# A change to a kernel

A Trainium2 kernel in raw Bass. Each change is traced through the code before it is run; then its result is given, and at the end why.

## The inputs

From the reference program:

~~~python
D_MODEL = 1024
BATCH = 1
SEQ = 128
DEPTH = 2
DEC_BATCH = 1
DEC_SEQ = 512
PAST_LEN = 128
GRID_W = 64
ROPE_BASE = 10000.0
NORM_EPS = 1e-6
Q_BLOCK = 128
F_GROUPS = 4
F_CH = 64
D_FOURIER = F_GROUPS * F_CH
DIFF_HEADS = 4
DIFF_DH = 64
D_DIFF = DIFF_HEADS * 2 * DIFF_DH
MLA_HEADS = 4
MLA_Q_RANK = 256
MLA_KV_RANK = 128
MLA_NOPE = 64
MLA_ROPE = 32
MLA_V = 64
D_MLA = MLA_HEADS * MLA_V
D_MIX = D_FOURIER + D_DIFF + D_MLA
IN_SPLITS = (D_FOURIER, D_DIFF, D_DIFF, D_DIFF, MLA_Q_RANK, MLA_KV_RANK, MLA_ROPE)
IN_COLS = sum(IN_SPLITS)
IN_OFFSETS = tuple(int(o) for o in np.cumsum(IN_SPLITS)[:-1])
N_EXPERTS = 16
EC_CAPACITY_FACTOR = 2
EXPERT_FF = 1024
N_MOD = 6
kernel_name = 'hybrid_fourier_diffattn_mla_ec_dit_step'
_drawn_inputs = setup_inputs
def setup_inputs(seed: int = 0) -> dict:
    key = jax.random.key(seed)
    ks = jax.random.split(key, 26)
    f32 = jnp.float32
    nrm = lambda k, shape, s=1.0: (jax.random.normal(k, shape, f32) * s)
    return {
        'x_prompt': nrm(ks[0], (BATCH, SEQ, D_MODEL)),
        'x_sample': nrm(ks[1], (DEC_BATCH, DEC_SEQ, D_MODEL)),
        'cache_diff_k': nrm(ks[2], (DEC_BATCH, DEPTH, PAST_LEN, DIFF_HEADS, 2 * DIFF_DH)),
        'cache_diff_v': nrm(ks[3], (DEC_BATCH, DEPTH, PAST_LEN, DIFF_HEADS, 2 * DIFF_DH)),
        'cache_mla_ckv': nrm(ks[4], (DEC_BATCH, DEPTH, PAST_LEN, MLA_KV_RANK)),
        'cache_mla_kpe': nrm(ks[5], (DEC_BATCH, DEPTH, PAST_LEN, MLA_ROPE)),
        'c': nrm(ks[6], (DEC_BATCH, D_MODEL)),
        'c_ctx': nrm(ks[7], (D_MODEL,)),
        'w_ada': nrm(ks[8], (DEPTH, D_MODEL, N_MOD * D_MODEL), 0.5 * D_MODEL ** -0.5),
        'b_ada': nrm(ks[9], (DEPTH, N_MOD * D_MODEL), 0.02),
        'g_attn': 1.0 + nrm(ks[10], (DEPTH, D_MODEL), 0.1),
        'g_ffn': 1.0 + nrm(ks[11], (DEPTH, D_MODEL), 0.1),
        'w_in': nrm(ks[12], (DEPTH, D_MODEL, IN_COLS), D_MODEL ** -0.5),
        'w_four': nrm(ks[13], (DEPTH, F_GROUPS, F_CH, F_CH), F_CH ** -0.5),
        'diff_lambda': nrm(ks[14], (DEPTH, 4, DIFF_DH), 0.1),
        'g_subln': 1.0 + nrm(ks[15], (DEPTH, 2 * DIFF_DH), 0.1),
        'g_mla_q': 1.0 + nrm(ks[16], (DEPTH, MLA_Q_RANK), 0.1),
        'w_mla_uq': nrm(ks[17], (DEPTH, MLA_Q_RANK, MLA_HEADS * (MLA_NOPE + MLA_ROPE)), MLA_Q_RANK ** -0.5),
        'g_mla_kv': 1.0 + nrm(ks[18], (DEPTH, MLA_KV_RANK), 0.1),
        'w_mla_ukv': nrm(ks[19], (DEPTH, MLA_KV_RANK, MLA_HEADS * (MLA_NOPE + MLA_V)), MLA_KV_RANK ** -0.5),
        'w_out': nrm(ks[20], (DEPTH, D_MIX, D_MODEL), D_MIX ** -0.5),
        'w_router': nrm(ks[21], (DEPTH, D_MODEL, N_EXPERTS), D_MODEL ** -0.5),
        'w_e_gate': nrm(ks[22], (DEPTH, N_EXPERTS, D_MODEL, EXPERT_FF), D_MODEL ** -0.5),
        'w_e_up': nrm(ks[23], (DEPTH, N_EXPERTS, D_MODEL, EXPERT_FF), D_MODEL ** -0.5),
        'w_e_down': nrm(ks[24], (DEPTH, N_EXPERTS, EXPERT_FF, D_MODEL), EXPERT_FF ** -0.5),
        'g_final': 1.0 + nrm(ks[25], (D_MODEL,), 0.1),
    }
def setup_inputs(seed=0):
    import zlib
    import numpy as np
    out = dict(_drawn_inputs(seed))
    spreads = {}
    factors = {'cache_mla_ckv': 7.161, 'cache_mla_kpe': 8.0, 'g_subln': 2.681, 'g_mla_q': 8.0}
    for name, (base, spread) in spreads.items():
        noise = np.random.default_rng([zlib.crc32(name.encode()), seed]).standard_normal(out[name].shape)
        drawn = base * np.exp(spread * noise) if base else spread * noise
        out[name] = jnp.asarray(drawn.astype(out[name].dtype))
    for name, factor in factors.items():
        out[name] = (out[name] * factor).astype(out[name].dtype)
    return out
~~~

## The kernel

This version passes the check below. Parts that the changes do not touch are left out, as marked.

~~~python
from contextlib import ExitStack
import numpy as np
import concourse.bass as bass
from concourse import mybir
F32 = mybir.dt.float32
F32R = mybir.dt.float32r
ALU = mybir.AluOpType
ACT = mybir.ActivationFunctionType
AX = mybir.AxisListType
P = 128
D = 1024
KD = D // P
DEPTH = 2
CTX, LAT, PAST = 128, 512, 128
TOK = CTX + LAT
NB = TOK // P
KEYS = LAT + PAST
GRID_W = 64
ROPE_BASE = 10000.0
EPS = 1e-6
HEADS = 4
DH = 64
NOPE, ROPE, VDIM = 64, 32, 64
QM = NOPE + ROPE
F_CH = 64
E_N = 16
PAIRS = E_N // 2
CAP = 2 * LAT // E_N
CAPX = 2 * CTX // E_N
SLOT_TOK = CAP + CAPX
N_MOD = 6
# ... lines 32 to 42 left out
K_ID, K_ROTD, K_ROTM = 0, 128, 256
K_ROPED = K_ROTM + QM
K_ROPEM = K_ROPED + 2 * LAT
# ... lines 46 to 54 left out
GROUPS_OF_PAIR = [(0, GATE, 0), (0, UP, 0), (0, GATE, 1), (0, UP, 1), (1, GATE, 0), (1, UP, 0), (1, GATE, 1), (1, UP, 1),
                  (0, DOWN, 0), (0, DOWN, 1), (1, DOWN, 0), (1, DOWN, 1)]
PIECES = 4
YE_AT = 5664
SPLIT_AT = 10144
ARENA = SPLIT_AT + 4 * KD * 2 * SLOT_TOK
XROW = 32
# ... lines 62 to 68 left out
    def __init__(self, sem, per, setup=0, step=1):
        self.sem, self.per, self.setup, self.step = sem, per, setup, step
    def at(self, turn, k):
        return turn * (self.per * self.step) + (self.setup + k) * self.step
def build(nc, a):
    ctx = ExitStack()
    with ctx:
        def sb(name, shape):
            return ctx.enter_context(nc.sbuf_tensor(name, shape, F32))
        def signal(name, per, setup=0, step=1):
            return Signal(ctx.enter_context(nc.semaphore(name)), per, setup, step)
        def reused(first, *later):
            for name, shape, dt in (first, *later):
                with nc.sbuf_tensor(name, shape, dt) as t:
                    yield t
        xT = sb("xT", [P, KD, TOK])
        consts = sb("consts", [P, K_W])
        ones = sb("ones", [P, P])
        scr = sb("scr", [P, 2, TOK])
        rstd, back = reused(("rstd", [P, TOK], F32), ("back", [P, LAT], F32R))
        ctx.enter_context(nc.sbuf_tensor("rstd_place", [P, TOK], F32))
        rope_a = sb("rope_a", [P, 2, LAT])
        vec_rows = sb("vec_rows", [N_VEC, P])
        vecT = sb("vecT", [P, N_VEC])
        mod = sb("mod", [P, N_MOD * KD, 2])
# ... lines 94 to 108 left out
        chanw = sb("chanw", [P, 2, 2, P])
        k_rows = sb("k_rows", [P, HEADS * P])
# ... lines 111 to 120 left out
        gates = sb("gates", [SLOT_TOK, 2])
        ring, ring_lo = reused(("ring", [P, RING, KD, 512], F32), ("ring_lo", [P, RING, KD, 512], F32R))
        ctx.enter_context(nc.sbuf_tensor("ring_place", [P, RING, KD, 512], F32))
        hT, w_hi = reused(("hT", [P, KD, TOK], F32), ("w_hi", [P, PIECES, 2, 512], F32R))
        ctx.enter_context(nc.sbuf_tensor("hT_place", [P, KD, TOK], F32))
        with nc.sbuf_tensor("arena", [P, ARENA], F32) as arena:
            pass
        ctx.enter_context(nc.sbuf_tensor("arena_front", [P, YE_AT], F32))
        ye_hi, yex, ye_lo = (ctx.enter_context(nc.sbuf_tensor(n, [P, D], F32R)) for n in ("ye_hi", "yex", "ye_lo"))
        backx = ctx.enter_context(nc.sbuf_tensor("backx", [P, CTX], F32R))
        ctx.enter_context(nc.sbuf_tensor("arena_middle", [P, SPLIT_AT - YE_AT - 3 * D - CTX], F32))
        xs_hi, xs_lo = (ctx.enter_context(nc.sbuf_tensor(n, [P, KD, 2, SLOT_TOK], F32R)) for n in ("xs_hi", "xs_lo"))
        hm_hi, hm_lo = (ctx.enter_context(nc.sbuf_tensor(n, [P, 2, KD, SLOT_TOK], F32R)) for n in ("hm_hi", "hm_lo"))
        def region(at, *dims):
            n = int(np.prod(dims))
            v = arena[:, at:at + n]
            if len(dims) == 2:
                v = v.rearrange("p (a b) -> p a b", a=dims[0])
            if len(dims) == 3:
                v = v.rearrange("p (a b c) -> p a b c", a=dims[0], b=dims[1])
            return v
        qT = region(0, HEADS, TOK)
        kT = region(2560, HEADS, CTX + KEYS)
        v_rows = region(5632, NB, HEADS * P)
        vm_rows = region(5632, NB + 1, HEADS * VDIM)
        ckvT = region(8192, CTX + KEYS)
        kpeT = region(8960, CTX + KEYS)
        y_mla = region(9728, 2, TOK)
        probs = region(11008, 2, 2, TOK)
        cqT = region(11008, 2, TOK)
        chan_rows = region(11008, NB, 2, 2 * P)
        probsT = region(13568, 2, NB, P)
        zfT = region(13568, 2, TOK)
        ckv_rows = region(14848, P)
        kpe_rows = region(14976, ROPE)
        dprod = region(15008, 2, DH)
        yT = hT
        h_rows = region(0, NB, D)
        pick = region(5120, 4, 2 * CAP)
        pickx = region(5632, 2 * CAPX)
        slot_rows = region(YE_AT, D)
        slotx_rows = rope_a[:, :, :].rearrange("p a b -> p (a b)")
        hm_rows = [scr[:, :, :].rearrange("p a b -> p (a b)")[:, 0:D], region(YE_AT + 2 * D, D)]
        aff = region(8864, TOK)
        sel = k_rows[0:E_N, 0:2 * CAP].rearrange("e (i c) -> e i c", i=2)
        selx = k_rows[0:E_N, 2 * CAP:2 * CAP + 4 * XROW].rearrange("e (a i c) -> e a i c", a=2, i=2)
        pos = region(9504, TOK)[0:E_N, :]
        work = region(7840, TOK)
        mask = region(5792, TOK)
        cond_rows = region(0, P)[0:3 * KD, :]
        cond_e = region(P, P)[0:2 * KD, :]
        x_rows = hT[:, :, :].rearrange("p a b -> p (a b)").rearrange("p (b d) -> p b d", b=NB)
        ident = consts[:, K_ID:K_ID + P]
        rot_diff = consts[:, K_ROTD:K_ROTD + P]
        rot_mla = consts[:, K_ROTM:K_ROTM + QM]
        cos_d, sin_d = consts[:, K_ROPED:K_ROPED + LAT], consts[:, K_ROPED + LAT:K_ROPED + 2 * LAT]
        cos_m, sin_m = consts[:, K_ROPEM:K_ROPEM + LAT], consts[:, K_ROPEM + LAT:K_ROPEM + 2 * LAT]
        iota = consts[:, K_IOTA:K_IOTA + CAP]
        eps = consts[:, K_EPS:K_EPS + 1]
        S = [ctx.enter_context(nc.psum_tensor(f"S{i}", [P, 1024], F32)) for i in range(2)]
        T = ctx.enter_context(nc.psum_tensor("T", [P, 1024], F32))
        U = ctx.enter_context(nc.psum_tensor("U", [P, 1024], F32))
        lat_bank = [T[:, 0:512], T[:, 512:1024]]
        ctx_bank = [U[:, 0:512], U[:, 512:1024]]
        sum_lat, sum_ctx = S[0][:, 0:512], S[0][:, 512:512 + CTX]
        rot_bank = S[1][:, 0:512]
        misc_bank = S[1][:, 512:1024]
# ... lines 188 to 219 left out
        mix_ps, mix_sb = signal("mix_ps", KD), signal("mix_sb", KD)
        outs_done = signal("outs_done", OUTS, 0, 16)
        lg_ps, lg_shift, lg_exp, aff_rows = (signal(n, 1) for n in ("lg_ps", "lg_shift", "lg_exp", "aff_rows"))
        aff_ps, pos_done, pr_ps = (signal(n, 1) for n in ("aff_ps", "pos_done", "pr_ps"))
        pr_sb = signal("pr_sb", 1, 1)
        hr_ps, hr_v, hr_a = signal("hr_ps", NB), signal("hr_v", NB), signal("hr_a", NB)
        pick_done, lg_rows, xg_rows = (signal(n, 1) for n in ("pick_done", "lat_rows_sb", "ctx_rows_sb"))
# ... lines 227 to 233 stand in the diff
        silu_done, hm_done = signal("silu_done", 4), signal("hm_done", 4)
        th_ps, hh_done, hl_done = signal("th_ps", 2), signal("hh_done", 2), signal("hl_done", 2)
        t_clear = signal("t_clear", 1)
        ye0_hi, ye0_lo = signal("ye0_hi", 2), signal("ye0_lo", 2)
        ye1_hi, rows_done = signal("ye1_hi", 2), signal("rows_done", 1)
        add_ps, add_sb = signal("add_ps", KD), signal("add_sb", KD, 1)
# ... lines 240 to 245 left out
        def _(sp):
# ... lines 247 to 253 left out
            with sp.Fori(0, DEPTH) as l:
# ... lines 255 to 267 left out
                def load(i, src, last_read):
# ... lines 269 to 271 left out
                    rows = src.rearrange("(k p) n -> p k n", p=P)
                    n = rows.shape[2]
                    sp.dma_start(ring[:, i % RING, :, 0:n], rows).then_inc(slot_in[i % RING].sem, 16)
# ... lines 275 to 285 left out
                def small_weights():
# ... lines 287 to 294 left out
                    for j in range(4):
                        half = (j % 2) * F_CH
# ... lines 297 to 310 left out
                def expert_piece(pair, j):
                    later, j = divmod(j, PAIR_CHUNKS)
                    i, matrix, half = GROUPS_OF_PAIR[j]
# ... lines 314 to 329 left out
        def _(g):
# ... lines 331 to 334 left out
            g.memset(pos_rows[:, :, E_N:E_N + 2], -1.0).then_inc(fill_done.sem, 1)
# ... lines 336 to 345 left out
        def _(pe):
# ... lines 347 to 349 left out
            pe.sem_inc(gr_ps.sem, RING)
            pe.sem_inc(piece_ps.sem, PIECES - 1)
# ... lines 352 to 359 left out
            pe.transpose(misc_bank[:, 0:3 * KD], cond_rows[:, :], ident[0:3 * KD, 0:3 * KD]).then_inc(cond_ps.sem, 1)
# ... lines 361 to 373 left out
            def wide_norm(l, which):
                for k in range(KD):
# ... lines 376 to 378 left out
                    pe.matmul(sum_ctx, ones[:, :], scr[:, k % 2, 0:CTX], **flags).then_inc(sq_used.sem, 1)
            with pe.Fori(0, DEPTH) as l:
                turn = l * (LAYER_CHUNKS // RING * 16)
                pe.wait_ge(vec_in.sem, vec_in.at(l + 1, 0))
                pe.transpose(misc_bank[:, 0:N_VEC], vec_rows[:, :], ident[0:N_VEC, 0:N_VEC]).then_inc(vec_ps.sem, 1)
# ... lines 384 to 421 left out
                for u, c0, m in ((0, 0, P), (1, P, P), (2, 2 * P, P), (3, C_END - C_CQ - QM, QM)):
                    lat, cx = unit_banks(u)
# ... lines 424 to 436 left out
                pe.transpose(misc_bank[0:QM, P:2 * P], cache_kpe[:, :], ident).then_inc(tr_ps.sem, 1)
# ... lines 438 to 443 left out
                for h in range(HEADS):
                    u = 4 + h
                    lat, cx = unit_banks(u)
# ... lines 447 to 452 left out
                for h in range(HEADS):
                    u = 8 + h
                    lat, _ = unit_banks(u)
# ... lines 456 to 471 left out
                pe.transpose(misc_bank[:, P:P + ROPE], kpeT[NOPE:QM, 0:P], ident[NOPE:QM, NOPE:QM]).then_inc(tr_ps.sem, 1)
# ... lines 473 to 475 left out
                def scores(it):
                    kind, h, b = ITS[it]
                    k0, nk = key_cols(b)
                    for comp, g in enumerate(groups(it)):
                        if g % GROUPS >= 2:
                            pe.wait_ge(exp_done.sem, exp_done.at(l, g - 1))
                        rows = slice(0, QM) if kind == "mla" else slice(comp * DH, (comp + 1) * DH)
# ... lines 483 to 497 left out
                def apply_probs(it):
# ... lines 499 to 504 left out
                    for j, kb in enumerate(blocks):
                        if kind == "mla":
                            half = (h % 2) * VDIM
# ... lines 508 to 526 left out
                for c, u0 in ((CH_Q, 12), (CH_K, 16)):
                    w = slot(turn, c)
                    for h in range(HEADS):
                        u = u0 + h
                        lat, cx = unit_banks(u)
# ... lines 532 to 546 left out
                for j in range(2):
                    lat, cx = unit_banks(20 + j)
# ... lines 549 to 575 left out
                for j in range(2):
                    lat, cx = S[0][:, 0:512], ctx_bank[1][:, 0:CTX]
                    if j == 0:
                        lat, cx = U[:, 0:512], S[0][:, 512:512 + CTX]
                    pe.wait_ge(fa_sb.sem, fa_sb.at(l, NB))
                    for part in range(2):
                        cols = slice(part * P, (part + 1) * P)
# ... lines 583 to 585 left out
                    for part in range(2):
                        cols = slice(part * P, (part + 1) * P)
# ... lines 588 to 601 left out
                for c in range(2):
                    w = slot(turn, CH_OUT + c)
                    for m in range(4):
                        n = 4 * c + m
                        if n >= 2:
                            pe.wait_ge(mix_sb.sem, mix_sb.at(l, n - 1))
# ... lines 608 to 611 left out
                pe.wait_ge(mix_sb.sem, mix_sb.at(l, KD))
# ... lines 613 to 634 left out
                for b in range(NB):
                    mm = pe.transpose(T[:, b * E_N:(b + 1) * E_N], pos[:, b * P:(b + 1) * P], ident[0:E_N, 0:E_N])
                mm.then_inc(pr_ps.sem, 1)
                def gather_lat(u):
                    pe.wait_ge(pick_done.sem, pick_done.at(u, 1))
                    for half in range(2):
                        for b in range(4):
                            mm = pe.matmul(U[:, half * 512:(half + 1) * 512], pick[:, b, :],
                                           h_rows[:, b + 1, half * 512:(half + 1) * 512], start=(b == 0), stop=(b == 3))
                    mm.then_inc(gl_ps.sem, 1)
                def gather_ctx(u):
                    pe.wait_ge(lg_rows.sem, lg_rows.at(u, 1))
                    for half in range(2):
                        mm = pe.matmul(U[0:2 * CAPX, half * 512:(half + 1) * 512], pickx[:, :],
                                       h_rows[:, 0, half * 512:(half + 1) * 512], start=True, stop=True)
                    mm.then_inc(gx_ps.sem, 1)
                def turn_lat(u):
                    pe.wait_ge(xg_rows.sem, xg_rows.at(u, 1))
                    for k in range(KD):
                        mm = pe.transpose(U[:, k * P:(k + 1) * P], slot_rows[:, k * P:(k + 1) * P], ident)
                    mm.then_inc(tl_ps.sem, 1)
                def turn_ctx(u):
                    n = 2 * CAPX
                    for k in range(KD):
                        mm = pe.transpose(S[0][:, k * n:(k + 1) * n], slotx_rows[0:n, k * P:(k + 1) * P], ident[0:n, 0:n])
                    mm.then_inc(tx_ps.sem, 1)
                u = l * (PAIRS + 1)
                pe.wait_ge(hr_v.sem, hr_v.at(l, NB))
                pe.wait_ge(hr_a.sem, hr_a.at(l, NB))
                gather_lat(u)
# ... lines 665 to 678 stand in the diff
                    def group(g, between={}):
                        i, matrix, half = GROUPS_OF_PAIR[g]
                        if matrix == DOWN:
                            out = T[0:SLOT_TOK, half * 512:(half + 1) * 512]
                        else:
                            out = S[half][0:SLOT_TOK, matrix * 512:(matrix + 1) * 512]
                        for piece in range(PIECES):
                            n = g * PIECES + piece
                            pe.wait_ge(lo_done.sem, lo_done.at(t, n + 1))
                            for kk in range(2):
                                k = 2 * piece + kk
                                x_hi = hm_hi[:, i, k, :] if matrix == DOWN else xs_hi[:, k, i, :]
                                x_lo = hm_lo[:, i, k, :] if matrix == DOWN else xs_lo[:, k, i, :]
                                w_low = ring_lo[:, g % RING, k, :]
                                pe.matmul(out, x_lo, w_hi[:, piece, kk, :], start=(k == 0), stop=False)
                                pe.matmul(out, x_hi, w_hi[:, piece, kk, :], start=False, stop=False)
# ... lines 695 to 701 stand in the diff
                            c0 = (j // 4) * 512 + (j % 4) * SLOT_TOK
# ... lines 703 to 710 stand in the diff
                        for b in range(4):
                            pe.matmul(out[0:CAP, :], pick[:, b, i * CAP:(i + 1) * CAP], cur_gate[:, b + 1, i:i + 1],
                                      start=(b == 0), stop=(b == 3))
# ... lines 714 to 735 stand in the diff
                    turn_ctx(u)
                    group(9)
                    pe.wait_ge(hl_done.sem, hl_done.at(t, 2))
                    pe.wait_ge(ye0_lo.sem, ye0_lo.at(t, 1))
                    group(10)
                    pe.wait_ge(sel_done.sem, sel_done.at(t, 1))
                    pe.matmul(U[:, 0:LAT], sel[:, :, :].rearrange("e i c -> e (i c)"), pos[:, CTX:TOK], start=True, stop=True)
                    pe.matmul(U[:, 512:512 + CTX], selx[:, :, :, :].rearrange("e a i c -> e (a i c)"), pos[:, 0:CTX],
                              start=True, stop=True).then_inc(place_ps.sem, 1)
                    pe.wait_ge(ye0_lo.sem, ye0_lo.at(t, 2))
                    group(11)
# ... lines 747 to 753 stand in the diff
            for b in range(NB):
                if b >= 2:
                    pe.wait_ge(fin_v.sem, b - 1)
                    pe.wait_ge(fin_a.sem, b - 1)
                if b == 0:
                    pe.wait_ge(rms_done.sem, rms_done.at(DEPTH, 1))
                for k in range(KD):
                    mm = pe.transpose(S[b % 2][:, k * P:(k + 1) * P], hT[:, k, b * P:(b + 1) * P], ident)
                mm.then_inc(fin_ps.sem, 1)
        @block.scalar
        def _(act):
# ... lines 765 to 772 left out
            def squares(l, which):
                for k in range(KD):
                    if k >= 2:
                        act.wait_ge(sq_used.sem, sq_used.at(l, which * KD + k - 1))
                    if which == 1:
                        act.wait_ge(mix_sb.sem, mix_sb.at(l, k + 1))
                    act.activation(scr[:, k % 2, :], xT[:, k, :], ACT.Square).then_inc(sq_done.sem, 1)
# ... lines 780 to 788 left out
            with act.Fori(0, DEPTH) as l:
                act.wait_ge(add_sb.sem, add_sb.at(l * (PAIRS + 1), 0))
                squares(l, 0)
                root(D, sq_used.sem, sq_used.at(l, KD), l, 1, rms_done.sem)
                for c in range(ADA_CHUNKS):
# ... lines 794 to 796 left out
                    act.activation(scr[:, c % 2, 0:512], lat_bank[c % 2], ACT.Copy).then_inc(adar_sb.sem, 1)
# ... lines 798 to 801 left out
                def ctx_copy(u, dst):
                    act.wait_ge(unit_ps.sem, unit_ps.at(l, u + 1))
                    m = dst.shape[0]
                    act.activation(dst, ctx_bank[u % 2][0:m, 0:dst.shape[1]], ACT.Copy).then_inc(unit_ctx.sem, 1)
                def narrow_square(n, src, lat_ready):
                    act.wait_ge(*lat_ready)
                    act.activation(scr[:, n % 2, :], src, ACT.Square).then_inc(nsq_done.sem, 1)
# ... lines 809 to 815 left out
                act.activation(kpeT[NOPE:QM, 0:CTX], ctx_bank[1][NOPE:QM, 0:CTX], ACT.Copy).then_inc(unit_ctx.sem, 1)
# ... lines 817 to 821 left out
                act.activation(kpeT[NOPE:QM, TOK:TOK + PAST], misc_bank[NOPE:QM, P:2 * P], ACT.Copy).then_inc(tr_sb.sem, 1)
# ... lines 823 to 834 left out
                act.activation(kpe_rows[:, :], misc_bank[:, P:P + ROPE], ACT.Copy).then_inc(tr_sb.sem, 1)
# ... lines 836 to 862 left out
                for b in range(NB):
                    act.wait_ge(v_ps.sem, v_ps.at(l, b + 1))
                    act.activation(v_rows[:, b, :], S[0][:, (b % 2) * 512:(b % 2 + 1) * 512], ACT.Copy).then_inc(v_sb.sem, 1)
# ... lines 866 to 873 left out
                act.activation(k_rows[:, :], misc_bank, ACT.Copy).then_inc(tr_sb.sem, 1)
                act.wait_ge(tr_sb.sem, tr_sb.at(l, 4))
                act.dma_start(a["new_diff_k"][0, l].rearrange("t h d -> t (h d)"), k_rows[:, :]).then_inc(outs_done.sem, 16)
# ... lines 877 to 895 left out
                root(D, sq_used.sem, sq_used.at(l, 2 * KD), l, 8, rms_done.sem)
# ... lines 897 to 900 left out
                for b in range(NB):
                    act.wait_ge(hr_ps.sem, hr_ps.at(l, b + 1))
                    act.activation(h_rows[:, b, 512:1024], S[b % 2][:, 512:1024], ACT.Copy).then_inc(hr_a.sem, 1)
                def copy_lat_rows(u):
                    act.wait_ge(gl_ps.sem, gl_ps.at(u, 1))
                    act.activation(slot_rows, U[:, :], ACT.Copy).then_inc(lg_rows.sem, 1)
                def copy_ctx_rows(u):
                    act.wait_ge(gx_ps.sem, gx_ps.at(u, 1))
                    act.activation(slotx_rows[0:2 * CAPX, :], U[0:2 * CAPX, :], ACT.Copy).then_inc(xg_rows.sem, 1)
                def high_lat(u):
                    act.wait_ge(tl_ps.sem, tl_ps.at(u, 1))
                    act.activation(xs_hi[:, :, :, 0:CAP], U[:, :].rearrange("p (k i c) -> p k i c", k=KD, i=2), ACT.Copy)\
                       .then_inc(xl_hi.sem, 1)
                def high_ctx(u):
                    act.wait_ge(tx_ps.sem, tx_ps.at(u, 1))
                    act.activation(xs_hi[:, :, :, CAP:SLOT_TOK],
                                   S[0][:, 0:KD * 2 * CAPX].rearrange("p (k i c) -> p k i c", k=KD, i=2), ACT.Copy)\
# ... lines 918 to 923 left out
                def out_rows(i, half, done):
                    cols = slice(half * 512, (half + 1) * 512)
                    act.activation(ye_hi[i * CAP:(i + 1) * CAP, cols], T[0:CAP, cols], ACT.Copy)
                    act.activation(yex[i * XROW:i * XROW + CAPX, cols], T[CAP:SLOT_TOK, cols], ACT.Copy)\
                       .then_inc(done.sem, 1)
                with act.Fori(0, PAIRS) as pair:
                    t = l * PAIRS + pair
                    u = l * (PAIRS + 1) + pair + 1
                    def high_pieces(g):
                        act.wait_ge(slot_in[g % RING].sem,
                                    (l * LAYER_CHUNKS + DENSE_CHUNKS + pair * PAIR_CHUNKS) * (16 // RING) + (g // RING + 1) * 16)
                        for piece in range(PIECES):
                            if piece < PIECES - 1:
                                act.wait_ge(piece_ps.sem, piece_ps.at(t, (g - 1) * (PIECES - 1) + piece + 1))
                            else:
                                act.wait_ge(gr_ps.sem, gr_ps.at(t, g))
                            act.activation(w_hi[:, piece, :, :], ring[:, g % RING, 2 * piece:2 * piece + 2, :], ACT.Copy)\
                               .then_inc(hi_done.sem, 1)
                    def silu(i, half):
                        act.wait_ge(gr_ps.sem, gr_ps.at(t, 4 * i + 2 * half + 1))
                        act.activation(hm_rows[i][0:SLOT_TOK, half * 512:(half + 1) * 512], S[half][0:SLOT_TOK, 0:512], ACT.Silu)\
                           .then_inc(silu_done.sem, 1)
                    def high_middle(i):
                        act.wait_ge(th_ps.sem, th_ps.at(t, i + 1))
                        act.activation(hm_hi[:, i, :, :].rearrange("p (b j) c -> p b (j c)", b=2),
# ... lines 949 to 960 stand in the diff
                    high_pieces(3)
                    silu(0, 1)
                    high_pieces(4)
                    high_pieces(5)
# ... lines 965 to 985 left out
            act.wait_ge(add_sb.sem, add_sb.at(DEPTH * (PAIRS + 1), 0))
            squares(DEPTH, 0)
            root(D, sq_used.sem, sq_used.at(DEPTH, KD), DEPTH, 1, rms_done.sem)
            for b in range(NB):
                act.wait_ge(fin_ps.sem, b + 1)
                act.activation(arena[:, b * D + 512:(b + 1) * D], S[b % 2][:, 512:1024], ACT.Copy).then_inc(fin_a.sem, 1)
        @block.vector
        def _(ve):
            count = [0]
            def link(ins):
                count[0] += 1
                ins.then_inc(step_v, 1)
# ... lines 998 to 1002 left out
            for k in range(KD):
                ve.wait_ge(xt_ps.sem, k + 1)
                ve.tensor_copy(xT[:, k, 0:CTX], ctx_bank[k % 2][:, 0:CTX])
                ve.tensor_copy(xT[:, k, CTX:TOK], lat_bank[k % 2]).then_inc(xt_sb.sem, 1)
            ve.wait_ge(cond_ps.sem, 1)
# ... lines 1008 to 1013 stand in the diff
                for k in range(KD):
                    ve.tensor_tensor(hT[:, k, :], xT[:, k, :], rstd[:, :], ALU.mult).then_inc(xn_done.sem, 1)
            with ve.Fori(0, DEPTH) as l:
                ve.sem_clear(step_v)
# ... lines 1018 to 1022 left out
                for c in range(ADA_CHUNKS):
                    ve.wait_ge(ada_ps.sem, ada_ps.at(l, c + 1))
                    ve.tensor_tensor(mod[:, 4 * c:4 * c + 4, :], ctx_bank[c % 2][:, 0:8].rearrange("p (m s) -> p m s", s=2),
# ... lines 1026 to 1028 left out
                for which in range(2):
                    g0 = N_MOD * KD + which * KD
                    s0 = (3 * which + 1) * KD
                    ins = ve.scalar_tensor_tensor(out=gain[:, which, :, :], in0=mod[:, s0:s0 + KD, :], scalar=1.0,
                                                  in1=vecT[:, g0:g0 + KD].unsqueeze(2).broadcast_to([P, KD, 2]),
                                                  op0=ALU.add, op1=ALU.mult)
                ins.then_inc(gain_sb.sem, 1)
# ... lines 1036 to 1045 left out
                def lat_copy(u, dst):
                    ve.wait_ge(unit_ps.sem, unit_ps.at(l, u + 1))
                    ve.tensor_copy(dst, lat_bank[u % 2][0:dst.shape[0], :]).then_inc(unit_lat.sem, 1)
                def rope_parts(u, dst, rows, cos, sin):
# ... lines 1050 to 1055 left out
                    ve.tensor_tensor(rope_a[rows, r % 2, :], z, sin[rows, :], ALU.mult).then_inc(unit_lat.sem, 1)
                    rope_n[0] += 1
                def rope_add(r, dst, rows):
                    ve.wait_ge(rope_ps.sem, rope_ps.at(l, r + 1))
                    ve.tensor_tensor(dst, rot_bank[rows, :], dst, ALU.add).then_inc(rope_sb.sem, 1)
                def narrow_scale(n, dst, g_col):
                    ve.wait_ge(nrms_done.sem, nrms_done.at(l, n + 1))
                    for j, blk in enumerate(dst):
                        ins = ve.scalar_tensor_tensor(out=blk, in0=blk, scalar=g_col[:, j:j + 1], in1=rstd[:, :],
                                                      op0=ALU.mult, op1=ALU.mult)
                    ins.then_inc(nscaled.sem, 1)
# ... lines 1067 to 1077 left out
                for h in range(HEADS):
                    ins = ve.tensor_copy(kT[NOPE:QM, h, :], kpeT[NOPE:QM, :])
                ins.then_inc(kpe_spread.sem, 1)
# ... lines 1081 to 1090 left out
                def attention(first, last):
                    for i in range(first, last + 3):
# ... lines 1093 to 1118 left out
                        if i - 3 >= first:
# ... lines 1120 to 1123 left out
                            if kind == "mla":
                                half = slice((h % 2) * VDIM, (h % 2 + 1) * VDIM)
                                ins = ve.tensor_copy(y_mla[half, h // 2, b * P:(b + 1) * P], U[half, c0:c0 + P])
                            else:
                                ins = ve.tensor_copy(yT[:, 2 + h, b * P:(b + 1) * P], U[:, c0:c0 + P])
                            ins.then_inc(o_sb.sem, 1)
# ... lines 1130 to 1140 left out
                for j in range(2):
                    lat, cx = (U[:, 0:512], S[0][:, 512:512 + CTX]) if j == 0 else (S[0][:, 0:512], ctx_bank[1][:, 0:CTX])
                    ve.wait_ge(fb_ps.sem, fb_ps.at(l, j + 1))
                    ve.tensor_copy(yT[:, j, CTX:TOK], lat)
                    ve.tensor_copy(yT[:, j, 0:CTX], cx).then_inc(fb_sb.sem, 1)
                attention(ATT_IT, 2 * ATT_IT)
# ... lines 1147 to 1161 stand in the diff
                logits = T[:, 0:NB * E_N].rearrange("p (b e) -> p b e", b=NB)
                link(ve.reduce_max(lmax[:, :], logits, AX.X))
                ve.tensor_tensor(lg[:, :, :], logits, lmax[:, :].unsqueeze(2).broadcast_to([P, NB, E_N]), ALU.subtract)\
                  .then_inc(lg_shift.sem, 1)
                ve.wait_ge(outs_done.sem, outs_done.at(l + 1, 0))
# ... lines 1167 to 1169 left out
                ve.tensor_tensor(lg[:, :, :], lg[:, :, :], lmax[:, :].unsqueeze(2).broadcast_to([P, NB, E_N]), ALU.mult)\
                  .then_inc(aff_rows.sem, 1)
                def rows_of_h(b):
                    ve.wait_ge(hr_ps.sem, hr_ps.at(l, b + 1))
                    ve.tensor_copy(h_rows[:, b, 0:512], S[b % 2][:, 0:512]).then_inc(hr_v.sem, 1)
# ... lines 1175 to 1177 left out
                ve.tensor_copy(aff[0:E_N, 0:CTX], U[0:E_N, 512:512 + CTX])
                link(ve.tensor_copy(aff[0:E_N, CTX:TOK], U[0:E_N, 0:LAT]))
                link(ve.tensor_copy(work[0:E_N, :], aff[0:E_N, :]))
                for cols, cap in ((slice(0, CTX), CAPX), (slice(CTX, TOK), CAP)):
                    for _ in range(cap // 8):
                        link(ve.max(top8[:, :], work[0:E_N, cols]))
# ... lines 1184 to 1191 left out
                ve.tensor_copy(pos_rows[:, :, 0:E_N], T[:, 0:NB * E_N].rearrange("p (b e) -> p b e", b=NB)).then_inc(pr_sb.sem, 1)
                def choose(u, first):
                    ve.wait_ge(pr_sb.sem, pr_sb.at(l, 1))
                    link(ve.tensor_copy(cur[:, :, :], pos_rows[:, :, first]))
                    for i in range(2):
                        ve.tensor_tensor(pick[:, :, i * CAP:(i + 1) * CAP], iota.unsqueeze(1).broadcast_to([P, 4, CAP]),
                                         cur[:, 1:NB, i].unsqueeze(2).broadcast_to([P, 4, CAP]), ALU.is_equal)
                    ve.tensor_tensor(pickx[:, :].rearrange("p (i c) -> p i c", i=2),
                                     iota[:, 0:CAPX].unsqueeze(1).broadcast_to([P, 2, CAPX]),
                                     cur[:, 0, :].unsqueeze(2).broadcast_to([P, 2, CAPX]), ALU.is_equal)\
                      .then_inc(pick_done.sem, 1)
                def low_lat(u):
                    ve.wait_ge(xl_hi.sem, xl_hi.at(u, 1))
                    ve.tensor_tensor(xs_lo[:, :, :, 0:CAP], U[:, :].rearrange("p (k i c) -> p k i c", k=KD, i=2),
                                     xs_hi[:, :, :, 0:CAP].bitcast(F32), ALU.subtract).then_inc(xl_lo.sem, 1)
                def low_ctx(u):
                    ve.wait_ge(xx_hi.sem, xx_hi.at(u, 1))
                    ve.tensor_tensor(xs_lo[:, :, :, CAP:SLOT_TOK],
                                     S[0][:, 0:KD * 2 * CAPX].rearrange("p (k i c) -> p k i c", k=KD, i=2),
                                     xs_hi[:, :, :, CAP:SLOT_TOK].bitcast(F32), ALU.subtract).then_inc(xx_lo.sem, 1)
                def low_rows(i, half, hi_ready):
                    ve.wait_ge(*hi_ready)
                    cols = slice(half * 512, (half + 1) * 512)
                    ve.tensor_tensor(ye_lo[i * CAP:(i + 1) * CAP, cols], T[0:CAP, cols],
                                     ye_hi[i * CAP:(i + 1) * CAP, cols].bitcast(F32), ALU.subtract)
# ... lines 1217 to 1225 stand in the diff
                low_ctx(u)
                for zeros in (ye_hi, yex, ye_lo, back, backx):
                    ve.memset(zeros[:, :].bitcast(F32), 0.0)
                ve.memset(T[0:SLOT_TOK, :], 0.0).then_inc(t_clear.sem, 1)
                with ve.Fori(0, PAIRS) as pair:
# ... lines 1231 to 1233 left out
                    count[0] = 0
                    def low_pieces(g, between={}):
                        for piece in range(PIECES):
                            ve.wait_ge(hi_done.sem, hi_done.at(t, g * PIECES + piece + 1))
                            k = slice(2 * piece, 2 * piece + 2)
# ... lines 1239 to 1245 stand in the diff
                        rows = hm_rows[i][0:SLOT_TOK, half * 512:(half + 1) * 512]
                        ve.scalar_tensor_tensor(out=rows, in0=S[half][0:SLOT_TOK, 512:1024], scalar=gates[:, i:i + 1], in1=rows,
                                                op0=ALU.mult, op1=ALU.mult).then_inc(hm_done.sem, 1)
                    def low_middle(i):
                        ve.wait_ge(hh_done.sem, hh_done.at(t, i + 1))
                        ve.tensor_tensor(hm_lo[:, i, :, :].rearrange("p (b j) c -> p b (j c)", b=2),
                                         U[:, :].rearrange("p (b n) -> p b n", b=2)[:, :, 0:4 * SLOT_TOK],
# ... lines 1253 to 1256 left out
                    low_pieces(0)
                    low_rows(1, 0, (ye1_hi.sem, ye1_hi.at(u - 1, 1)))
                    low_rows(1, 1, (ye1_hi.sem, ye1_hi.at(u - 1, 2))).then_inc(rows_done.sem, 1)
                    low_pieces(1)
                    ve.wait_ge(gate_sb.sem, gate_sb.at(t, 1))
                    choose(u, bass.ds(pair * 2 + 2, 2))
                    for copy in range(2):
                        ve.tensor_copy(selx[:, copy, :, :],
                                       ident[0:E_N, bass.ds(pair * 2, 2)].unsqueeze(2).broadcast_to([E_N, 2, XROW]))
                    ve.tensor_copy(sel[:, :, :], ident[0:E_N, bass.ds(pair * 2, 2)].unsqueeze(2).broadcast_to([E_N, 2, CAP]))\
# ... lines 1267 to 1281 stand in the diff
                    low_middle(1)
                    low_ctx(u)
                    low_rows(0, 0, (ye0_hi.sem, ye0_hi.at(t, 1))).then_inc(ye0_lo.sem, 1)
                    low_pieces(10)
                    low_rows(0, 1, (ye0_hi.sem, ye0_hi.at(t, 2))).then_inc(ye0_lo.sem, 1)
                    low_pieces(11)
                    ve.wait_ge(place_ps.sem, place_ps.at(t, 1))
                    ve.tensor_scalar(back[:, :], U[:, 0:LAT], consts[:, K_SLOT:K_SLOT + 1], None, ALU.is_equal)
                    ve.tensor_scalar(backx[:, :], U[:, 512:512 + CTX], consts[:, K_SLOTX:K_SLOTX + 1], None, ALU.is_equal)\
                      .then_inc(back_done.sem, 1)
                u = l * (PAIRS + 1) + PAIRS
# ... lines 1293 to 1299 stand in the diff
                ve.scalar_tensor_tensor(out=hT[:, k, :], in0=xT[:, k, :], scalar=condT[:, 2 * KD + k:2 * KD + k + 1],
                                        in1=rstd[:, :], op0=ALU.mult, op1=ALU.mult).then_inc(xn_done.sem, 1)
            for b in range(NB):
                ve.wait_ge(fin_ps.sem, b + 1)
                ve.tensor_copy(arena[:, b * D:b * D + 512], S[b % 2][:, 0:512]).then_inc(fin_v.sem, 1)
# ... lines 1305 to 1307 left out
_OUTS = [("y_prompt", (1, CTX, D)), ("y_sample", (1, LAT, D)), ("new_diff_k", (1, DEPTH, CTX, HEADS, 2 * DH)),
         ("new_diff_v", (1, DEPTH, CTX, HEADS, 2 * DH)), ("new_mla_ckv", (1, DEPTH, CTX, P)),
         ("new_mla_kpe", (1, DEPTH, CTX, ROPE))]
def _rope_tables(dim):
    rows = LAT // GRID_W
    row = np.repeat(np.arange(rows, dtype=np.float32), GRID_W)
    col = np.tile(np.arange(GRID_W, dtype=np.float32), rows)
# ... lines 1315 to 1317 left out
    return np.cos(ang).astype(np.float32).T, np.sin(ang).astype(np.float32).T
def _constants():
# ... lines 1320 to 1329 left out
    c[:, K_ROPED:K_ROPED + LAT] = np.tile(cos, (4, 1))
    c[:, K_ROPED + LAT:K_ROPED + 2 * LAT] = np.tile(sin, (4, 1))
    cos, sin = _rope_tables(ROPE)
    c[0:NOPE, K_ROPEM:K_ROPEM + LAT] = 1.0
    c[NOPE:QM, K_ROPEM:K_ROPEM + LAT] = np.tile(cos, (2, 1))
    c[NOPE:QM, K_ROPEM + LAT:K_ROPEM + 2 * LAT] = np.tile(sin, (2, 1))
# ... lines 1336 to 1369 left out
~~~

## The check

Each version is built for the chip and then run in the instruction-level simulator with its race detector on. The run must end, and the outputs must be finite and agree with the reference within bounds. A version can fail by a data race, a semaphore race, a deadlock, NaN or inf, wrong values, a read of memory that it has not written, or a refusal by the build. The simulator fills memory that was never written with NaN and refuses most reads of bytes that still belong to an earlier tile.

## Change 1, to the kernel above

~~~diff
--- before.py
+++ after.py
@@ -227,7 +227,8 @@
         gl_ps, gx_ps, tl_ps, tx_ps = (signal(n, 1) for n in ("gl_ps", "gx_ps", "tl_ps", "tx_ps"))
         xl_hi, xl_lo, xx_hi, xx_lo = (signal(n, 1) for n in ("xl_hi", "xl_lo", "xx_hi", "xx_lo"))
         gate_cols, gate_ps, gate_sb = (signal(n, 1) for n in ("gate_cols", "gate_ps", "gate_sb"))
-        sel_done, place_ps, back_done = (signal(n, 1) for n in ("sel_done", "place_ps", "back_done"))
+        sel_done, place_ps = (signal(n, 1) for n in ("sel_done", "place_ps"))
+        back_done = signal("back_done", 1, 1)
         hi_done, lo_done = (signal(n, 12 * PIECES) for n in ("hi_done", "lo_done"))
         piece_ps = signal("piece_ps", 12 * (PIECES - 1), PIECES - 1)
         gr_ps = signal("gr_ps", 12, RING)
@@ -665,14 +666,13 @@
                 gather_ctx(u)
                 turn_lat(u)
                 turn_ctx(u)
-                def scatter(v, n):
-                    if n >= 2:
-                        pe.wait_ge(add_sb.sem, add_sb.at(v, n - 1))
+                def scatter(v, n, lat, cx, ahead):
+                    if n >= ahead:
+                        pe.wait_ge(add_sb.sem, add_sb.at(v, n - ahead + 1))
                     cols = slice(n * P, (n + 1) * P)
-                    pe.matmul(lat_bank[n % 2], ye_hi[:, cols], back[:, :], start=True, stop=False)
-                    pe.matmul(lat_bank[n % 2], ye_lo[:, cols], back[:, :], start=False, stop=True)
-                    pe.matmul(ctx_bank[n % 2][:, 0:CTX], yex[:, cols], backx[:, :], start=True, stop=True)\
-                      .then_inc(add_ps.sem, 1)
+                    pe.matmul(lat, ye_hi[:, cols], back[:, :], start=True, stop=False)
+                    pe.matmul(lat, ye_lo[:, cols], back[:, :], start=False, stop=True)
+                    pe.matmul(cx, yex[:, cols], backx[:, :], start=True, stop=True).then_inc(add_ps.sem, 1)
                 with pe.Fori(0, PAIRS) as pair:
                     t = l * PAIRS + pair
                     u = l * (PAIRS + 1) + pair + 1
@@ -695,7 +695,7 @@
                                 mm = pe.matmul(out, x_hi, w_low, start=False, stop=(k == KD - 1))
                             mm.then_inc(piece_ps.sem if piece < PIECES - 1 else gr_ps.sem, 1)
                             if piece in between:
-                                scatter(u - 1, between[piece])
+                                scatter(u - 1, between[piece], T[:, 0:LAT], T[:, 512:512 + CTX], 1)
                     def turn_middle(i):
                         pe.wait_ge(hm_done.sem, hm_done.at(t, 2 * i + 2))
                         for j in range(KD):
@@ -703,8 +703,7 @@
                             mm = pe.transpose(U[:, c0:c0 + SLOT_TOK], hm_rows[i][0:SLOT_TOK, j * P:(j + 1) * P],
                                               ident[0:SLOT_TOK, 0:SLOT_TOK])
                         mm.then_inc(th_ps.sem, 1)
-                    pe.wait_ge(xx_lo.sem, xx_lo.at(u - 1, 1))
-                    group(0)
+                    pe.wait_ge(back_done.sem, back_done.at(t, 0))
                     pe.wait_ge(gate_cols.sem, gate_cols.at(t, 1))
                     for i in range(2):
                         out = U[:, 256 + i:257 + i]
@@ -714,22 +713,24 @@
                         mm = pe.matmul(out[CAP:SLOT_TOK, :], pickx[:, i * CAPX:(i + 1) * CAPX], cur_gate[:, 0, i:i + 1],
                                        start=True, stop=True)
                     mm.then_inc(gate_ps.sem, 1)
+                    pe.wait_ge(xx_lo.sem, xx_lo.at(u - 1, 1))
+                    group(0)
                     pe.wait_ge(rows_done.sem, rows_done.at(u - 1, 1))
+                    group(1, {1: 0, 3: 1})
+                    group(2, {2: 2})
+                    group(3, {1: 3})
+                    pe.wait_ge(hm_done.sem, hm_done.at(t, 1))
+                    group(4, {1: 4})
                     pe.wait_ge(gate_sb.sem, gate_sb.at(t, 1))
-                    group(1, {1: 0, 3: 1})
-                    group(2, {1: 2, 3: 3})
-                    group(3, {1: 4, 3: 5})
-                    pe.wait_ge(hm_done.sem, hm_done.at(t, 1))
-                    group(4, {0: 6, 2: 7})
-                    pe.wait_ge(add_sb.sem, add_sb.at(u - 1, KD))
                     turn_middle(0)
-                    group(5)
+                    group(5, {1: 5})
                     pe.wait_ge(hl_done.sem, hl_done.at(t, 1))
                     gather_lat(u)
-                    group(6)
+                    group(6, {1: 6})
                     gather_ctx(u)
-                    group(7)
+                    group(7, {0: 7})
                     turn_lat(u)
+                    pe.wait_ge(add_sb.sem, add_sb.at(u - 1, KD))
                     group(8)
                     pe.wait_ge(xl_lo.sem, xl_lo.at(u, 1))
                     turn_middle(1)
@@ -747,7 +748,7 @@
                 u = l * (PAIRS + 1) + PAIRS
                 pe.wait_ge(rows_done.sem, rows_done.at(u, 1))
                 for n in range(KD):
-                    scatter(u, n)
+                    scatter(u, n, lat_bank[n % 2], ctx_bank[n % 2][:, 0:CTX], 2)
                 pe.wait_ge(add_sb.sem, add_sb.at(u, KD))
             wide_norm(DEPTH, 0)
             pe.wait_ge(xn_done.sem, xn_done.at(DEPTH, KD))
@@ -949,12 +950,12 @@
                                        U[:, :].rearrange("p (b n) -> p b n", b=2)[:, :, 0:4 * SLOT_TOK], ACT.Copy)\
                            .then_inc(hh_done.sem, 1)
                     high_pieces(0)
+                    act.wait_ge(gate_ps.sem, gate_ps.at(t, 1))
+                    act.activation(gates[:, :], U[0:SLOT_TOK, 256:258], ACT.Copy).then_inc(gate_sb.sem, 1)
                     act.wait_ge(gr_ps.sem, gr_ps.at(t, 0))
                     act.wait_ge(t_clear.sem, t_clear.at(l, 1))
                     out_rows(1, 0, ye1_hi)
                     out_rows(1, 1, ye1_hi)
-                    act.wait_ge(gate_ps.sem, gate_ps.at(t, 1))
-                    act.activation(gates[:, :], U[0:SLOT_TOK, 256:258], ACT.Copy).then_inc(gate_sb.sem, 1)
                     high_pieces(1)
                     silu(0, 0)
                     high_pieces(2)
@@ -1008,6 +1009,7 @@
             link(ve.tensor_copy(condT[:, :], misc_bank[:, 0:3 * KD]))
             ve.tensor_copy(condP[:, :, 0:2], condT[:, 0:2 * KD].rearrange("p (s k) -> p k s", s=2)).then_inc(cond_sb.sem, 1)
             ve.sem_inc(add_sb.sem, 1)
+            ve.sem_inc(back_done.sem, 1)
             ve.sem_inc(pr_sb.sem, 1)
             def normalise(l, which):
                 ve.wait_ge(rms_done.sem, rms_done.at(l, which + 1))
@@ -1147,15 +1149,15 @@
                 ve.wait_ge(o_sb.sem, o_sb.at(l, 2 * ATT_IT))
                 for h in range(HEADS):
                     narrow_scale(2 + h, [yT[:, 2 + h, :]], gsub)
-                def residual(n, gate_block):
-                    ve.scalar_tensor_tensor(out=xT[:, n, CTX:TOK], in0=lat_bank[n % 2], scalar=mod[:, gate_block + n, 1:2],
+                def residual(n, gate_block, lat, cx):
+                    ve.scalar_tensor_tensor(out=xT[:, n, CTX:TOK], in0=lat, scalar=mod[:, gate_block + n, 1:2],
                                             in1=xT[:, n, CTX:TOK], op0=ALU.mult, op1=ALU.add)
-                    return ve.scalar_tensor_tensor(out=xT[:, n, 0:CTX], in0=ctx_bank[n % 2][:, 0:CTX],
+                    return ve.scalar_tensor_tensor(out=xT[:, n, 0:CTX], in0=cx,
                                                    scalar=mod[:, gate_block + n, 0:1], in1=xT[:, n, 0:CTX],
                                                    op0=ALU.mult, op1=ALU.add)
                 for n in range(KD):
                     ve.wait_ge(mix_ps.sem, mix_ps.at(l, n + 1))
-                    residual(n, 2 * KD).then_inc(mix_sb.sem, 1)
+                    residual(n, 2 * KD, lat_bank[n % 2], ctx_bank[n % 2][:, 0:CTX]).then_inc(mix_sb.sem, 1)
                 ve.wait_ge(mix_sb.sem, mix_sb.at(l, KD))
                 normalise(l, 1)
                 ve.wait_ge(lg_ps.sem, lg_ps.at(l, 1))
@@ -1217,9 +1219,9 @@
                     at = i * XROW
                     return ve.tensor_tensor(yex[2 * XROW + at:2 * XROW + at + CAPX, cols], T[CAP:SLOT_TOK, cols],
                                             yex[at:at + CAPX, cols].bitcast(F32), ALU.subtract)
-                def add_back(v, n):
+                def add_back(v, n, lat, cx):
                     ve.wait_ge(add_ps.sem, add_ps.at(v, n + 1))
-                    residual(n, 5 * KD).then_inc(add_sb.sem, 1)
+                    residual(n, 5 * KD, lat, cx).then_inc(add_sb.sem, 1)
                 u = l * (PAIRS + 1)
                 choose(u, slice(0, 2))
                 low_lat(u)
@@ -1239,7 +1241,7 @@
                             ve.tensor_tensor(ring_lo[:, g % RING, k, :], ring[:, g % RING, k, :],
                                              w_hi[:, piece, :, :].bitcast(F32), ALU.subtract).then_inc(lo_done.sem, 1)
                             if piece in between:
-                                add_back(u - 1, between[piece])
+                                add_back(u - 1, between[piece], T[:, 0:LAT], T[:, 512:512 + CTX])
                     def middle(i, half):
                         ve.wait_ge(silu_done.sem, silu_done.at(t, 2 * i + half + 1))
                         ve.wait_ge(gr_ps.sem, gr_ps.at(t, 4 * i + 2 * half + 2))
@@ -1267,15 +1269,15 @@
                       .then_inc(sel_done.sem, 1)
                     low_pieces(2, {1: 0, 3: 1})
                     middle(0, 0)
-                    low_pieces(3, {1: 2, 3: 3})
-                    low_pieces(4, {1: 4, 3: 5})
+                    low_pieces(3, {2: 2})
+                    low_pieces(4, {1: 3})
                     middle(0, 1)
-                    low_pieces(5, {0: 6, 2: 7})
+                    low_pieces(5, {1: 4})
                     low_middle(0)
-                    low_pieces(6)
+                    low_pieces(6, {1: 5})
                     middle(1, 0)
-                    low_pieces(7)
-                    low_pieces(8)
+                    low_pieces(7, {1: 6})
+                    low_pieces(8, {0: 7})
                     middle(1, 1)
                     low_lat(u)
                     low_pieces(9)
@@ -1293,7 +1295,7 @@
                 low_rows(1, 0, (ye1_hi.sem, ye1_hi.at(u, 1)))
                 low_rows(1, 1, (ye1_hi.sem, ye1_hi.at(u, 2))).then_inc(rows_done.sem, 1)
                 for n in range(KD):
-                    add_back(u, n)
+                    add_back(u, n, lat_bank[n % 2], ctx_bank[n % 2][:, 0:CTX])
                 ve.wait_ge(add_sb.sem, add_sb.at(u, KD))
             ve.wait_ge(rms_done.sem, rms_done.at(DEPTH, 1))
             for k in range(KD):
~~~

### Trace

1. The diff, hunk by hunk.
- `back_done` becomes `signal("back_done", 1, 1)`, with setup 1.
- PE `scatter` takes its banks and an `ahead` distance.
- In-loop scatters target `T[:, 0:LAT]` and `T[:, 512:512 + CTX]` with ahead 1, instead of alternating T/U banks.
- The gate matmuls into `U[:, 256:258]` move before `group(0)` and before the `xx_lo` wait, behind `back_done.at(t, 0)`.
- The eight scatters spread over groups 1 to 7. The `gate_sb` wait moves to `turn_middle(0)`, and the `add_sb` KD wait moves to just before `group(8)`.
- The tail scatter passes the old banks with ahead 2.
- ScalarE's gates copy moves before `out_rows(1, ...)`.
- VectorE gains `ve.sem_inc(back_done.sem, 1)`, and `residual` and `add_back` take banks.
- The add_backs move to low_pieces 2 to 8.

2. `back_done` arithmetic. `at(t, 0)` is t + 1. The setup increment gives 1, so t=0 passes at once. For t=1 the wait is 2, reached by pair 0's `backx` write. For t=8 (layer 1) it is 9, which is 1 plus eight pairs. All increments come from VectorE, and the setup one precedes the loops. No second engine can meet the count.

3. Can the early gate matmul overwrite the previous pair's place result in U? VectorE reads `U[:, 0:LAT]` for `back`, then `U[:, 512:...]` for `backx`, and the latter carries the increment. VectorE is strict FIFO, so t + 1 covers both reads for pairs 1 to 7.

4. Pair 0 is harder. U then holds `turn_lat(u-1)`, read by `high_lat` on ScalarE and `low_lat` on VectorE. The `back_done` wait is already met, `turn_ctx` waits for nothing, and the `xx_lo` wait that used to close this now stands after the matmuls. Only `pe.wait_ge(gate_cols.sem, gate_cols.at(t, 1))` remains between them. The producer of `gate_cols` is left out. If it is VectorE inside the pair loop, it follows `low_lat`, which waited for `xl_hi`, so both readers are done. If it were GpSimd with no tie to `low_lat`, the write would race with those reads. The printed lines do not settle this. VectorE has omitted lines right before `low_pieces(0)`, where such a copy would fit, but they are not seen. This stays the open risk.

5. Other operands of the gate matmul. `pick` and `pickx` come from `choose(u-1)`, and PE waited on that `pick_done` in `gather_lat`. `cur_gate` is guarded by `gate_cols` as before. The next `choose(u)` waits for `gate_sb`, which follows `gate_ps`, so pick is not overwritten early.

6. ScalarE order: `high_pieces(0)`, wait `gate_ps`, copy to `gates`, then `out_rows(1, ...)`. Could this block? PE gives `gate_ps` without needing `group(0)`, so there is no cycle. Are old `gates` still in use? `middle(1,1)` of the previous pair reads them. PE waited for its `hm_done` in `turn_middle(1)`, and ScalarE's second `high_middle` waits on the resulting `th_ps`. Its call is in omitted lines, but `back_done` at t also follows `middle(1,1)` on VectorE, and `gate_ps` follows that wait. Closed.

7. U after the gates. The scatters no longer touch U. The next U write is `turn_middle(0)`, directly behind the `gate_sb` wait, so the ScalarE read is finished and no bank collision occurs. `gather_lat` follows `hl_done` 1, `gather_ctx` follows `lg_rows`, `turn_lat` follows `xg_rows`, and `turn_middle(1)` follows `xl_lo`.

8. T at its first scatter. Readers are `out_rows(1, ...)` on ScalarE and `low_rows(1, ...)` on VectorE. VectorE waits for `ye1_hi` 2 before the last of these, and PE waits for `rows_done` before `group(1)`. Its yex differences are in the same in-order stream. Scatter 0 therefore starts with T free and ye_hi, ye_lo and yex complete.

9. T between scatters. Scatter 1 waits for `add_sb.at(v, 1)`, scatter 2 for `at(v, 2)`, scatter 7 for `at(v, 7)`. That is `n - 1 + 1 = n`, the completion of add n-1. Both residual reads precede that increment. One pair of banks is safe with this distance. The fp32 output is 512 columns in bank 0 of T and 128 in bank 1, each opened by start=True. No other group is open in T, since groups 0 to 7 use S.

10. Deadlock, first trips. `high_pieces(2)` piece 1 needs group 1 piece 1, which is before scatter 0. VectorE then runs add 0. Scatter 1, after group 1 piece 3, needs add 0. Pieces 2 and 3 of low_pieces(2) need only group 1, whose last increment precedes scatter 1, so add 1 follows.

11. Middle trips. Scatter 2, after group 2 piece 2, needs add 1, already passed by VectorE once low_pieces(2) ended. Add 2 follows low_pieces(3) piece 2, which needs group 2 piece 2. Scatter 3, after group 3 piece 1, needs add 2. Add 3 follows low_pieces(4) piece 1, needing group 3 piece 1. `middle(0,1)` needs group 3, which ends without add 3. Scatter 4 needs add 3, and add 4 sits in low_pieces(5) after piece 1. No wait points backwards.

12. Last trips. Scatter 5 needs add 4. `turn_middle(0)` needs `middle(0,1)`, placed before low_pieces(5). `low_middle(0)` comes before low_pieces(6), so the `hl_done` wait after group 5 is fed. Add 5 is in low_pieces(6), add 6 in low_pieces(7) piece 1, and scatter 7 after group 7 piece 0 needs add 6. Add 7 is in low_pieces(8) piece 0, needing group 7 piece 0. The KD wait before `group(8)` needs add 7, which does not need group 8. Adds and scatters match at eight each.

13. Later writers. `group(8)` writes T only after add 7. `out_rows(0, ...)` needs T filled by a DOWN group, which completes after scatter 7 in PE order, so ye_hi and yex are not overwritten while read. `back` is rewritten only after `place_ps`.

14. The tail. `rows_done.at(u, 1)` precedes scatter 0, and VectorE has by then read U for back. Ahead 2 gives `add_sb.at(v, n - 1)`, the former wait, with the alternating banks of lat_bank and ctx_bank matching add_back.

15. Weighing. The scatter rearrangement closes on counts and order. The riskiest new access is the gate matmul into U at pair 0, which closes through `pe.wait_ge(gate_cols.sem, gate_cols.at(t, 1))` if that increment follows `low_lat` on VectorE. Its producer is unseen, so a data race there is the alternative. The forecast is a pass, with that reservation.

Verdict before the run: it passes the check (chance of passing: 73 in 100).

### Result

The version read memory that it had not written, or went out of bounds.

~~~text
RuntimeError: Attempt to read data for sbuf tensor ye_hi (id: 53) accessed memory that's potentially conflicting with
  - arena (line 126, 
~~~

## Trying a fix

The message, cut after its first conflict, reports a read of `ye_hi` (id 53) in bytes held through `arena`, allocated at line 126. `slot_rows = region(YE_AT, D)` covers exactly the bytes of `ye_hi`. After `gather_lat(u)`, `copy_lat_rows` waits only for `gl_ps` and fills `slot_rows`. The new `group(6, {1: 6})` and `group(7, {0: 7})` put scatters 6 and 7 behind that gather, so they still need the old `ye_hi`. `hm_rows[1]` likewise covers `ye_lo`: `silu(1, 1)` may write columns 512 to 1023 once group 6 is done, while scatter 7 reads 896 to 1023. A repair must issue every scatter before `gather_lat(u)` and before those `silu` writes, if `slot_rows` and `hm_rows[1]` keep their places. Returning all eight to groups 1 to 4, with matching adds, closes both.

~~~diff
--- before.py
+++ after.py
@@ -718,16 +718,16 @@
                     pe.wait_ge(rows_done.sem, rows_done.at(u - 1, 1))
                     group(1, {1: 0, 3: 1})
-                    group(2, {2: 2})
-                    group(3, {1: 3})
+                    group(2, {1: 2, 3: 3})
+                    group(3, {1: 4, 3: 5})
                     pe.wait_ge(hm_done.sem, hm_done.at(t, 1))
-                    group(4, {1: 4})
+                    group(4, {0: 6, 2: 7})
                     pe.wait_ge(gate_sb.sem, gate_sb.at(t, 1))
                     turn_middle(0)
-                    group(5, {1: 5})
+                    group(5)
                     pe.wait_ge(hl_done.sem, hl_done.at(t, 1))
                     gather_lat(u)
-                    group(6, {1: 6})
+                    group(6)
                     gather_ctx(u)
-                    group(7, {0: 7})
+                    group(7)
                     turn_lat(u)
                     pe.wait_ge(add_sb.sem, add_sb.at(u - 1, KD))
@@ -1270,13 +1270,13 @@
                     low_pieces(2, {1: 0, 3: 1})
                     middle(0, 0)
-                    low_pieces(3, {2: 2})
-                    low_pieces(4, {1: 3})
+                    low_pieces(3, {1: 2, 3: 3})
+                    low_pieces(4, {1: 4, 3: 5})
                     middle(0, 1)
-                    low_pieces(5, {1: 4})
+                    low_pieces(5, {0: 6, 2: 7})
                     low_middle(0)
-                    low_pieces(6, {1: 5})
+                    low_pieces(6)
                     middle(1, 0)
-                    low_pieces(7, {1: 6})
-                    low_pieces(8, {0: 7})
+                    low_pieces(7)
+                    low_pieces(8)
                     middle(1, 1)
                     low_lat(u)
~~~

Scatter 7 now follows piece 2 of group 4, before the `gr_ps` increment that releases `silu(1, 0)` and before `gather_lat(u)`, so neither alias is written early. With distance 1, each scatter waits for an add whose weight pieces need only earlier group pieces, up to add 7 in `low_pieces(5)`; no cycle appears. The gate matmul at pair 0 still rests on the unseen producer of `gate_cols`, likely VectorE behind `low_lat`. That is the main remaining risk. Chance of passing: 85 in 100.

The patched version passed the check.

The pass confirms that all scatters issued before group 4 ends stay clear of both aliases, though no run isolated the `ye_lo` one; the patched version was not run on a chip. It cures the fault but gives up the spread into groups 5 to 7. "each scatter waits for an add" is false for scatter 0, whose `if n >= ahead:` is not met. "A repair must issue every scatter before `gather_lat(u)`" is too strict as well: the bytes are overwritten by the ScalarE copy into `slot_rows`, so that copy could instead be made to wait until the last scatter has read `ye_hi`, if no scatter is left behind `gather_ctx(u)`, which waits for the copy. The `gate_cols` producer was a guess at left-out lines.

## Why change 1 failed

The rule that decides the case follows from the code and the message: where bytes have two names, every read under the old name must finish before a write under the new one.

`gather_ctx(u)` waits for `lg_rows`, the increment of the copy into `slot_rows`, so scatter 7 always came after the overwrite. Before the change, all eight scatters stood in groups 1 to 4, ahead of `gather_lat(u)` in PE order, and the copy waits for that gather's `gl_ps`; this order protected the reads. The `add_sb` KD wait before `turn_middle(0)` covered them too, but the patched version passed without moving it back. A chip would be harmed: by the code's own waits, scatter 7 multiplies gathered rows instead of expert output (not run on a chip).

The trace in hindsight. Step 13 went wrong. It claimed "ye_hi and yex are not overwritten while read" after considering only `out_rows(0, ...)`, and so assumed that only writes under the name `ye_hi` reach those bytes. The printed `slot_rows = region(YE_AT, D)`, beside `arena_front` of `YE_AT` columns, showed the alias.

Step 7 listed `gather_lat` only as a writer of U, without following its result through `act.activation(slot_rows, U[:, :], ACT.Copy)`. Step 8 established that the operands were complete at scatter 0, not that they lived to scatter 7. Step 15 was therefore false too: the scatter rearrangement does not close on counts and order, and the gate matmul into U was not the riskiest new access.

The alias of `hm_rows[1]` with `ye_lo` was missed as well. The place of `silu(1, 1)` on ScalarE is left out, so that is a second possible overwrite, not a proven one. The patched version removes it too. Step 4's open question about `gate_cols` concerns an order that the patch leaves unchanged; the patched version passed with it.

To carry over. When a change delays reads of a buffer carved from shared SBUF, compute the byte range of every alias and check that each later writer under another name, here `slot_rows` and `hm_rows[1]`, still comes after the last delayed read.
